# Order of the root, inverse and mean-subtraction steps in the feature-major layer norm, across ScalarE, VectorE and TensorE

A Trainium2 kernel in raw Bass, reviewed for correctness before it was run.

## The reference

~~~python
import jax, jax.numpy as jnp
from jax import lax
import numpy as np
D_MODEL = 1024
BATCH = 1
SEQ = 256
DEPTH = 2
DEC_BATCH = 8
DEC_SEQ = 8
PAST_LEN = 2048
PAGE_SIZE = 128
MIX_WIDTH = D_MODEL
A_WIDTH = MIX_WIDTH // 2
B_WIDTH = MIX_WIDTH - A_WIDTH
CHUNK_A = 128
A_HEADS = 4
A_HEAD_DIM = A_WIDTH // A_HEADS
B_EXPAND = 128
B_HEADS = B_WIDTH // B_EXPAND
B_DK = B_EXPAND
B_DV = B_WIDTH // B_HEADS
B_QK = B_HEADS * B_DK
CHUNK_B = 64
IN_COLS = 2 * A_WIDTH + 2 * B_QK + 2 * B_WIDTH
SPLITS = [A_WIDTH, 2 * A_WIDTH, 2 * A_WIDTH + B_QK, 2 * A_WIDTH + 2 * B_QK, 2 * A_WIDTH + 2 * B_QK + B_WIDTH]
D_FF = 2816
N_EXPERTS = 8
TOP_K = 2
N_DENSE = (DEPTH + 1) // 2
N_MOE = DEPTH // 2
ALPHA = (2.0 * DEPTH) ** 0.25
BETA = (8.0 * DEPTH) ** -0.25
LN_EPS = 1e-5
RMS_EPS = 1e-6
kernel_name = "hymba_gmlp_hgrn2_deepnorm_adaln_moe_step"
def layer_norm(x, w, b):
    xf = x.astype(jnp.float32)
    mu = jnp.mean(xf, -1, keepdims=True)
    var = jnp.mean(jnp.square(xf - mu), -1, keepdims=True)
    return ((xf - mu) * lax.rsqrt(var + LN_EPS) * w.astype(jnp.float32) + b.astype(jnp.float32)).astype(x.dtype)
def chunk_spatial_gate(u, vn, w_s, b_s):
    bsz, t_len = u.shape[:2]
    n_chunks = -(-t_len // CHUNK_A)
    pad = n_chunks * CHUNK_A - t_len
    vp = jnp.pad(vn, ((0, 0), (0, pad), (0, 0), (0, 0))).reshape(bsz, n_chunks, CHUNK_A, A_HEADS, A_HEAD_DIM)
    causal = jnp.tril(jnp.ones((CHUNK_A, CHUNK_A), bool))
    w = jnp.where(causal[None], w_s, 0)
    mixed = jnp.einsum('hts,bcshd->bcthd', w, vp) + b_s.T[None, None, :, :, None]
    mixed = mixed.reshape(bsz, n_chunks * CHUNK_A, A_HEADS, A_HEAD_DIM)[:, :t_len]
    return u * mixed
def hgrn2_chunked(q, k, logf, v, s0):
    bsz, t_len = q.shape[:2]
    c_len = CHUNK_B if t_len >= CHUNK_B else t_len
    n_chunks = -(-t_len // c_len)
    pad = n_chunks * c_len - t_len
    def prep(a):
        a = jnp.pad(a, ((0, 0), (0, pad), (0, 0), (0, 0)))
        return a.reshape(bsz, n_chunks, c_len, a.shape[2], a.shape[3]).transpose(1, 0, 3, 2, 4)
    qc, kc, gc, vc = prep(q), prep(k), prep(logf), prep(v)
    causal = jnp.tril(jnp.ones((c_len, c_len), bool))[:, :, None]
    def step(s, xs):
        qb, kb, gb, vb = xs
        bcum = jnp.cumsum(gb, axis=2)
        diff = bcum[:, :, :, None, :] - bcum[:, :, None, :, :]
        decay = jnp.exp(jnp.where(causal, diff, -jnp.inf))
        scores = jnp.einsum('bhtd,bhsd,bhtsd->bhts', qb, kb, decay)
        o = jnp.einsum('bhts,bhsv->bhtv', scores, vb) + jnp.einsum('bhtd,bhdv->bhtv', qb * jnp.exp(bcum), s)
        blast = bcum[:, :, -1:, :]
        s_new = jnp.exp(blast[:, :, 0, :])[..., None] * s + jnp.einsum('bhsd,bhsv->bhdv', kb * jnp.exp(blast - bcum), vb)
        return s_new, o
    s_fin, o = lax.scan(step, s0, (qc, kc, gc, vc))
    o = o.transpose(1, 0, 3, 2, 4).reshape(bsz, n_chunks * c_len, q.shape[2], v.shape[3])[:, :t_len]
    return o, s_fin
def token_mixer(h, s0, w_in, w_out, a_ln_w, a_ln_b, a_ws, a_bs, lb, b_norm_w):
    bsz, t_len, _ = h.shape
    proj = jnp.einsum('btd,de->bte', h, w_in)
    u, v, q, f, i, g = jnp.split(proj, SPLITS, axis=-1)
    u = jax.nn.gelu(u, approximate=False)
    vn = layer_norm(jax.nn.gelu(v, approximate=False), a_ln_w, a_ln_b)
    a_out = chunk_spatial_gate(u.reshape(bsz, t_len, A_HEADS, A_HEAD_DIM),
                               vn.reshape(bsz, t_len, A_HEADS, A_HEAD_DIM), a_ws, a_bs).reshape(bsz, t_len, A_WIDTH)
    lbh = lb.reshape(B_HEADS, B_DK)
    fg = lbh + (1.0 - lbh) * jax.nn.sigmoid(f.astype(jnp.float32).reshape(bsz, t_len, B_HEADS, B_DK))
    qq = jax.nn.silu(q.astype(jnp.float32)).reshape(bsz, t_len, B_HEADS, B_DK)
    ii = i.astype(jnp.float32).reshape(bsz, t_len, B_HEADS, B_DV)
    o, s_new = hgrn2_chunked(qq, 1.0 - fg, jnp.log(fg), ii, s0.astype(jnp.float32))
    o = o * lax.rsqrt(jnp.mean(o * o, -1, keepdims=True) + RMS_EPS) * b_norm_w.astype(jnp.float32)
    b_out = o.reshape(bsz, t_len, B_WIDTH) * jax.nn.silu(g.astype(jnp.float32))
    mix = jnp.concatenate([a_out, b_out.astype(h.dtype)], axis=-1)
    y = jnp.einsum('bte,ed->btd', mix, w_out)
    start = CHUNK_A * ((t_len - 1) // CHUNK_A)
    return y, s_new.astype(s0.dtype), vn[:, start:]
def swiglu(h, wg, wu, wd):
    return jnp.einsum('btf,fd->btd', jax.nn.silu(jnp.einsum('btd,df->btf', h, wg)) * jnp.einsum('btd,df->btf', h, wu), wd)
def moe_swiglu(h, w_router, e_gate, e_up, e_down):
    probs = jax.nn.softmax(jnp.einsum('btd,de->bte', h, w_router).astype(jnp.float32), axis=-1)
    top_v, top_i = lax.top_k(probs, TOP_K)
    top_v = top_v / jnp.sum(top_v, -1, keepdims=True)
    combine = jnp.sum(jax.nn.one_hot(top_i, N_EXPERTS, dtype=jnp.float32) * top_v[..., None], axis=-2)
    y = jnp.zeros_like(h)
    for e in range(N_EXPERTS):
        y = y + combine[..., e:e + 1].astype(h.dtype) * swiglu(h, e_gate[e], e_up[e], e_down[e])
    return y
def trunk(x, c, s_all, w_ada, b_ada, w_in, w_out, a_ln_w, a_ln_b, a_ws, a_bs, lb_all, b_norm_w,
          ln1_w, ln1_b, ln2_w, ln2_b, w_ff_gate, w_ff_up, w_ff_down, w_router, e_gate, e_up, e_down):
    c_act = jax.nn.silu(c)
    states, vrows = [], []
    for l in range(DEPTH):
        mod = jnp.einsum('bd,de->be', c_act, w_ada[l]) + b_ada[l]
        sh1, sc1, gt1, sh2, sc2, gt2 = [m[:, None, :] for m in jnp.split(mod, 6, axis=-1)]
        h = x * (1.0 + sc1) + sh1
        y, s_new, vn = token_mixer(h, s_all[l], w_in[l], w_out[l], a_ln_w[l], a_ln_b[l], a_ws[l], a_bs[l],
                                   lb_all[l], b_norm_w[l])
        x = layer_norm(ALPHA * x + gt1 * y, ln1_w[l], ln1_b[l])
        h = x * (1.0 + sc2) + sh2
        if l % 2 == 0:
            f_out = swiglu(h, w_ff_gate[l // 2], w_ff_up[l // 2], w_ff_down[l // 2])
        else:
            f_out = moe_swiglu(h, w_router[l // 2], e_gate[l // 2], e_up[l // 2], e_down[l // 2])
        x = layer_norm(ALPHA * x + gt2 * f_out, ln2_w[l], ln2_b[l])
        states.append(s_new)
        vrows.append(vn)
    return x, jnp.stack(states, axis=0), jnp.stack(vrows, axis=0)
def setup_inputs(seed: int = 0) -> dict:
    key = jax.random.key(seed)
    ks = jax.random.split(key, 32)
    def nrm(k, shape, scale):
        return jax.random.normal(k, shape, jnp.float32) * scale
    d = D_MODEL
    gate_offset = jnp.concatenate([jnp.zeros((2 * d,), jnp.float32), jnp.ones((d,), jnp.float32),
                                   jnp.zeros((2 * d,), jnp.float32), jnp.ones((d,), jnp.float32)])
    return {
        'x_prompt': nrm(ks[0], (BATCH, SEQ, d), 1.0),
        'x_sample': nrm(ks[1], (DEC_BATCH, DEC_SEQ, d), 1.0),
        'state_hgrn': nrm(ks[2], (DEPTH, DEC_BATCH, B_HEADS, B_DK, B_DV), 0.5),
        'c_prompt': nrm(ks[3], (BATCH, d), 1.0),
        'c_sample': nrm(ks[4], (DEC_BATCH, d), 1.0),
        'w_ada': nrm(ks[5], (DEPTH, d, 6 * d), 0.2 * d ** -0.5),
        'b_ada': nrm(ks[6], (DEPTH, 6 * d), 0.02) + gate_offset,
        'w_in': nrm(ks[7], (DEPTH, d, IN_COLS), d ** -0.5),
        'w_out': nrm(ks[8], (DEPTH, MIX_WIDTH, d), BETA * MIX_WIDTH ** -0.5),
        'a_ln_w': 1.0 + nrm(ks[9], (DEPTH, A_WIDTH), 0.02),
        'a_ln_b': nrm(ks[10], (DEPTH, A_WIDTH), 0.02),
        'a_ws': nrm(ks[11], (DEPTH, A_HEADS, CHUNK_A, CHUNK_A), CHUNK_A ** -0.5),
        'a_bs': 1.0 + nrm(ks[12], (DEPTH, A_HEADS, CHUNK_A), 0.02),
        'lb_logits': nrm(ks[13], (DEPTH, B_QK), 0.5),
        'b_norm_w': 1.0 + nrm(ks[14], (DEPTH, B_DV), 0.02),
        'ln1_w': 1.0 + nrm(ks[15], (DEPTH, d), 0.02),
        'ln1_b': nrm(ks[16], (DEPTH, d), 0.02),
        'ln2_w': 1.0 + nrm(ks[17], (DEPTH, d), 0.02),
        'ln2_b': nrm(ks[18], (DEPTH, d), 0.02),
        'w_ff_gate': nrm(ks[19], (N_DENSE, d, D_FF), d ** -0.5),
        'w_ff_up': nrm(ks[20], (N_DENSE, d, D_FF), d ** -0.5),
        'w_ff_down': nrm(ks[21], (N_DENSE, D_FF, d), BETA * D_FF ** -0.5),
        'w_router': nrm(ks[22], (N_MOE, d, N_EXPERTS), d ** -0.5),
        'e_gate': nrm(ks[23], (N_MOE, N_EXPERTS, d, D_FF), d ** -0.5),
        'e_up': nrm(ks[24], (N_MOE, N_EXPERTS, d, D_FF), d ** -0.5),
        'e_down': nrm(ks[25], (N_MOE, N_EXPERTS, D_FF, d), BETA * D_FF ** -0.5),
    }
def reference(x_prompt, x_sample, state_hgrn, c_prompt, c_sample, w_ada, b_ada, w_in, w_out, a_ln_w, a_ln_b,
              a_ws, a_bs, lb_logits, b_norm_w, ln1_w, ln1_b, ln2_w, ln2_b, w_ff_gate, w_ff_up, w_ff_down,
              w_router, e_gate, e_up, e_down):
    p = jax.nn.softmax(lb_logits.astype(jnp.float32), axis=0)
    lb_all = jnp.cumsum(p, axis=0) - p[0:1]
    weights = (w_ada, b_ada, w_in, w_out, a_ln_w, a_ln_b, a_ws, a_bs, lb_all, b_norm_w,
               ln1_w, ln1_b, ln2_w, ln2_b, w_ff_gate, w_ff_up, w_ff_down, w_router, e_gate, e_up, e_down)
    s_prompt0 = jnp.zeros((DEPTH, x_prompt.shape[0], B_HEADS, B_DK, B_DV), state_hgrn.dtype)
    y_prompt, state_hgrn_prompt, chunkv_prompt = trunk(x_prompt, c_prompt, s_prompt0, *weights)
    y_sample, state_hgrn_sample, chunkv_sample = trunk(x_sample, c_sample, state_hgrn, *weights)
    return (y_prompt, y_sample, state_hgrn_prompt, state_hgrn_sample, chunkv_prompt, chunkv_sample)
_drawn_inputs = setup_inputs
def setup_inputs(seed=0):
    import zlib
    import numpy as np
    out = dict(_drawn_inputs(seed))
    spreads = {}
    factors = {'a_ln_w': 8.018, 'a_ln_b': 8.204, 'a_bs': 4.836, 'b_norm_w': 6.038}
    for name, (base, spread) in spreads.items():
        noise = np.random.default_rng([zlib.crc32(name.encode()), seed]).standard_normal(out[name].shape)
        drawn = base * np.exp(spread * noise) if base else spread * noise
        out[name] = __import__('jax').numpy.asarray(drawn.astype(out[name].dtype))
    for name, factor in factors.items():
        out[name] = (out[name] * factor).astype(out[name].dtype)
    return out
~~~

## The kernel before

This version passed the check below.

Parts that the change does not touch are left out, as marked.

~~~python
from contextlib import ExitStack
import concourse.bass as bass
from concourse import mybir
ALU = mybir.AluOpType
ACT = mybir.ActivationFunctionType
AX = mybir.AxisListType
F32 = mybir.dt.float32
F32R = mybir.dt.float32r
I32 = mybir.dt.int32
P = 128
class Signal:
    def __init__(self, sem, per=1, base=0):
        self.sem, self.per, self.base = sem, per, base
    def at(self, turn, i=0):
        return turn * self.per + (self.base + i + 1)
def hybrid_trunk(nc, x_prompt, x_sample, state_hgrn, c_prompt, c_sample, w_ada, b_ada, w_in, w_out,
                 a_ln_w, a_ln_b, a_ws, a_bs, lb_logits, b_norm_w, ln1_w, ln1_b, ln2_w, ln2_b,
                 w_ff_gate, w_ff_up, w_ff_down, w_router, e_gate, e_up, e_down,
                 y_prompt, y_sample, st_prompt, st_sample, chunkv_prompt, chunkv_sample):
    D = x_prompt.shape[2]
    TP = x_prompt.shape[1]
    NB, DS = x_sample.shape[0], x_sample.shape[1]
    TS = NB * DS
    T = TP + TS
    DEPTH = w_ada.shape[0]
    KD = D // P
    H = a_ws.shape[1]
    AW = H * P
    NE = w_router.shape[2]
    DFF = w_ff_gate.shape[2]
    ALPHA = (2.0 * DEPTH) ** 0.25
    LN_EPS, RMS_EPS = 1e-5, 1e-6
    NM = 6 * KD
    NC = 1 + NB
    TILES = [(0, P), (P, P), (TP, TS)]
    NT = len(TILES)
    VTILES = [(0, 0, P), (1, P, P), (2, TP, TS)]
    H2 = [(half, t) for half in range(2) for t in range(NT)]
    OUT_BANK = (0, 1, 2, 4, 6, 5)
    POOL_OUT = (0, 1)
    CW = 256
    SLOT = KD * CW
    NFC = DFF // CW
    LEVELS = [64, 32, 16, 8, 4, 2, 1]
    NL = len(LEVELS) + 1
    assert TP == 2 * P and D == NFC * 0 + KD * P and DEPTH == 2 and DFF % CW == 0 and DS == 8
    WIN_ORDER = [6, 7, 4, 5, 8, 9, 2, 3, 0, 1, 10, 11]
    ADA_A = 2 * KD * P // CW
    NADA = 6 * D // CW
    NWIN = len(WIN_ORDER)
    NWO = D // CW
    RAW, SPL = 4, 3
    FFN_ORDER = [("gate", 0), ("up", 0)]
# ... lines 54 to 56 left out
    EB = [(c0, min(512, DFF - c0)) for c0 in range(0, DFF, 512)]
    NEB = len(EB)
    parts = [w // CW for _, w in EB]
    MOE_ORDER = []
# ... lines 61 to 72 left out
    MOE_AT = {key: i for i, key in enumerate(MOE_ORDER)}
    NR = len(MOE_ORDER)
# ... lines 75 to 78 left out
    NSPLIT = len(split_keys)
    NALL = DEPTH * NADA
    GROUPS = {(0, 1): 1, (0, 3): 1, (0, 5): 1, (1, 0): 1}
# ... lines 82 to 87 left out
    LATE = 6
    NEARLY = NALL - 2 * LATE
# ... lines 90 to 118 left out
    RAW_USES = times[:RAW]
    MOE_RAW0 = ring
    assert NR % SPL == 0 and NR % RAW == 0 and all(w % CW == 0 for _, w in EB)
    with ExitStack() as ctx:
        def sb(name, shape, dt=F32, c=ctx):
            return c.enter_context(nc.sbuf_tensor(name, shape, dt))
        def signal(name, per=1, base=0):
            return Signal(ctx.enter_context(nc.semaphore(name)), per, base)
# ... lines 127 to 137 left out
        lower_e = sb("lower_e", [P, NE, NE])
        eps = sb("eps", [P, 3])
        cT = sb("cT", [P, KD, 32])
        NV = NM + 4 * KD + H + 1
# ... lines 142 to 147 left out
        wide = sb("wide", [P, 2 * CW])
        nmean = wide[:, 0:T]
        w_rt = sb("w_rt", [P, KD, NE])
        V_ADA, V_LN1W, V_LN1B, V_LN2W, V_LN2B = 0, NM, NM + KD, NM + 2 * KD, NM + 3 * KD
        V_LB, V_BN = NM + 4 * KD, NM + 4 * KD + H
# ... lines 153 to 157 left out
        with ExitStack() as c1:
# ... lines 159 to 166 left out
            S = sb("S", [P, H, T], c=c1)
# ... lines 168 to 181 left out
            D_, Z = ze[:, 0], ze[:, 1]
# ... lines 183 to 187 left out
        with ExitStack() as c2:
# ... lines 189 to 196 left out
            G = sb("G", [P, NT, NE, P], F32R, c=c2)
# ... lines 198 to 225 left out
        with ExitStack() as c5:
# ... lines 227 to 229 left out
            GT = sb("GT", [P, T], F32R, c=c5)
        xg_hi, xg_lo = ([a[i] for a in (xg0, xg1)] for i in range(2))
        banks = ctx.enter_context(nc.psum_tensor("bank", [P, 8, 512], F32))
# ... lines 233 to 262 left out
        NEV = 4 * H + 4 * NT
# ... lines 264 to 311 left out
        stat_mm = signal("stat_mm", 2 * 3)
        stat_act = signal("stat_act", 2 * 5)
        stat_dve = signal("stat_dve", 2 * 2)
        less_mean = signal("less_mean", 2 * 3)
        xn_ready = signal("xn_ready", 8)
# ... lines 317 to 325 left out
        d_read = signal("d_read", KD)
        d_added = signal("d_added", KD)
        rt_mm = signal("rt_mm")
        rt_row = signal("rt_row")
        rt_T = signal("rt_T")
        spread_ready = signal("spread_ready", 2)
        rt_sub = signal("rt_sub")
        rt_exp = signal("rt_exp")
        sel_ready = signal("sel_ready")
        pos_mm = signal("pos_mm")
        rounds_ready = signal("rounds_ready")
        h2_T = signal("h2_T")
        h2_hi = signal("h2_hi")
        h2_lo = signal("h2_lo")
        G_ready = signal("G_ready", 2)
        posm_moved = signal("posm_moved")
        NF = KD // 2
        gx_mm = signal("gx_mm", NE // 2 * NF)
        xg_hi_ready = signal("xg_hi_ready", NE // 2 * NF)
        xg_lo_ready = signal("xg_lo_ready", NE // 2 * NF)
        w_used = signal("w_used", NR)
        e_silu = signal("e_silu", NE * NEB)
        ea_ready = signal("ea_ready", NE * NEB)
        eT_mm = signal("eT_mm", NE * NEB)
        ea_hi = signal("ea_hi", NE * NEB)
        ea_lo = signal("ea_lo", NE * NEB)
        yw_hi = signal("yw_hi", 2 * NE)
        yw_lo = signal("yw_lo", 2 * NE)
        GT_mm = signal("GT_mm", NE)
        GT_read = signal("GT_read", NE)
        wsl_ready = signal("wsl_ready", NE)
        sc_mm = signal("sc_mm", NE * KD)
        sc_read = signal("sc_read", NE * KD, base=1)
        flushed = signal("flushed", 2)
        x_added = signal("x_added", KD, base=KD)
        fin_in = signal("fin_in")
        out_T = signal("out_T", 2)
        f_var = signal("f_var")
        f_sd = signal("f_sd")
        f_scaled = signal("f_scaled")
        f_rs = signal("f_rs")
        f_by_rs = signal("f_by_rs")
        out_done = [signal(f"out_done{i}") for i in range(2 * NT)]
        outs = signal("outs")
        TQ = T // 4
        LN_SUM = 1.0 / (32.0 * D)
        QUARTER_SUMS, MEAN_SUMS, ROOT_ROWS = range(3)
        SUMS_COPIED, MEAN_SQUARED, MEAN_COPIED, ROOTED, ROOT_COPIED = range(5)
        VARIANCE, INVERSE = range(2)
        block = ctx.enter_context(nc.Block())
        def tiled(ap):
            return ap.rearrange("(k p) n -> p k n", p=P)
        def chunk_source(kind, l, c):
            if kind == "ada":
                return tiled(w_ada[l])[:, c % 2 * KD // 2:(c % 2 + 1) * KD // 2, c // 2 * 2 * CW:(c // 2 + 1) * 2 * CW]
            if kind == "win":
                return tiled(w_in[l])[:, :, c * CW:(c + 1) * CW]
            if kind == "wout":
                return tiled(w_out[l])[:, :, c * CW:(c + 1) * CW]
            if kind == "gate":
                return tiled(w_ff_gate[0])[:, :, c * CW:(c + 1) * CW]
            if kind == "up":
                return tiled(w_ff_up[0])[:, :, c * CW:(c + 1) * CW]
            return tiled(w_ff_down[0])[:, 2 * c:2 * c + 2, :]
        def slot_as(slot, kind):
            if kind == "down":
                return slot.rearrange("p (j n) -> p j n", n=D)
            return slot.rearrange("p (k n) -> p k n", n=2 * CW if kind == "ada" else CW)
        def expert_source(e, kind, b, i):
            c0, w = EB[b]
            if kind == "down":
                return tiled(e_down[0, e])[:, c0 // P + 2 * i:c0 // P + 2 * i + 2, :]
            k0, nk = i * KD // parts[b], KD // parts[b]
            return tiled((e_gate if kind == "gate" else e_up)[0, e])[:, k0:k0 + nk, c0:c0 + w]
        def expert_slot(buf, s, kind, b):
            n = D if kind == "down" else EB[b][1]
            return buf[:, s, :].rearrange("p (k n) -> p k n", n=n)
        def moe_raw(i):
            return (MOE_RAW0 + i) % RAW
        def raw_slot(s):
            if s < RAW:
                return raw[:, s, :]
            return st[:].rearrange("p a b v -> p (a b v)") if s == RAW else kdsp[:]
        @block.sync
        def _(sp):
            def load(key, s, old):
                if old and old[0] == "ada":
                    sp.wait_ge(ada_used.sem, old[1] + 1)
                elif old:
                    sp.wait_ge(lo_ready.sem, old[1] + 1)
                what = ("ada",) + divmod(key[1], NADA) if key[0] == "ada" else split_keys[key[1]]
                sp.dma_start(slot_as(raw_slot(s), what[0]), chunk_source(*what)).then_inc(raw_in[s].sem, 16)
            sp.dma_start(crow[0:1, :], c_prompt).then_inc(crow_in.sem, 16)
            sp.dma_start(crow[1:NC, :], c_sample).then_inc(crow_in.sem, 16)
            for n in range(4):
# ... lines 421 to 455 left out
        def _(pool):
# ... lines 457 to 491 left out
            link(pool.affine_select(out=lower_e[:], in_=ones[:, 0:NE * NE].rearrange("p (i j) -> p i j", j=NE),
                                    compare_op=ALU.is_ge, fill=0.0, base=-1, pattern=[[1, NE], [-1, NE]],
                                    channel_multiplier=0))
            link(pool.memset(eps[:, 0:1], LN_EPS))
            link(pool.memset(eps[:, 2:3], 32.0 * 32.0 * LN_EPS))
            pool.memset(eps[:, 1:2], RMS_EPS).then_inc(consts.sem, 1)
            def minus_mean(l, i):
                pool.wait_ge(stat_act.sem, stat_act.at(l, 5 * i + MEAN_COPIED))
                pool.wait_ge(sq_ready.sem, sq_ready.at(l, KD * i + KD - 1))
                pool.wait_ge(dev_ready.sem, dev_ready.at(l, KD * i + KD - 1))
# ... lines 502 to 557 left out
            pool.wait_ge(GT_mm.sem, rounds * NE)
            link(pool.tensor_tensor(ln_rows[:, 0, 0:1], eps[:, 0:1], eps[:, 1:2], ALU.add))
            pool.dma_start(ln_rows[:, 0, :], ln2_w[DEPTH - 1].partition_broadcast(P)).then_inc(fin_in.sem, 16)
            pool.dma_start(ln_rows[:, 1, :], ln2_b[DEPTH - 1].partition_broadcast(P)).then_inc(fin_in.sem, 16)
# ... lines 562 to 597 left out
        TOP_K = 2
        MW = P + 2 * NE
        NROWS = 7 * DEPTH + 1
# ... lines 601 to 603 left out
        def _(pe):
# ... lines 605 to 676 left out
                                            wh[:, kk, :], wl[:, kk, :], kk == 0, kk == KD - 1, w_moves=True)
                        else:
                            cols = slice(m * P, (m + 1) * P)
                            last = split_mm(b[:, 0:T], act_hi[:, kk, :], act_lo[:, kk, :],
                                            wh[:, kk, cols], wl[:, kk, cols], kk == 0, kk == KD - 1)
                    last.then_inc(proj.sem, 1)
                    n_proj[0] += 1
                    ada_group(l, w, m)
                    if (l, w, m) == (0, NWIN - 1, 0):
                        ada_turn()
            def level(l, i):
                if i < NL - 1:
                    pe.wait_ge(Z_ready.sem, Z_ready.at(l, i))
                if i:
                    pe.wait_ge(P_read.sem, P_read.at(l, i - 1))
                a, b = (Z, Z) if i < NL - 1 else (k, q)
                small = i == NL - 1 or LEVELS[i] < DS
                for t, t0, n in VTILES[:3 if small else 2]:
                    for h in range(H):
                        last = pe.matmul(bank[3 + t][0:n, h * P:h * P + n], a[:, h, t0:t0 + n], b[:, h, t0:t0 + n],
                                         start=True, stop=True)
                last.then_inc(lvl_done.sem, 1)
            def shift(l, i):
                pe.wait_ge(z_ready.sem, z_ready.at(l, KD * i))
                pe.matmul(sum_banks(i)[0][:, 0:T], ones[:], xT[:, 0, :], start=True, stop=True).then_inc(sh_mm.sem, 1)
            def pair_sums(l, i, m):
                a = sum_banks(i)[0]
                if m == 0:
                    pe.wait_ge(sh_ready.sem, sh_ready.at(l, i))
                pe.wait_ge(dev_ready.sem, dev_ready.at(l, KD * i + m + 1))
                pe.wait_ge(sq_ready.sem, sq_ready.at(l, KD * i + m + 1))
                first, end = m == 0, m == KD - 2
                for j in range(2):
                    pe.matmul(a[32 * j:32 * j + 32, 0:T], ones[:, 0:32], xT[:, m + j, :], start=first, stop=end)
                for j in range(2):
                    last = pe.matmul(a[64 + 32 * j:96 + 32 * j, 0:T], ones[:, 0:32], lnx[:, j, :], start=first, stop=end)
                    last.then_inc(sq_used.sem, 1)
            def statistics(l, i):
                a, b = sum_banks(i)
                pe.wait_ge(stat_act.sem, stat_act.at(l, 5 * i + SUMS_COPIED))
                for c, rs in ((a, slice(0, 64)), (b, slice(64, 128))):
                    for j in range(4):
                        last = pe.matmul(c[32 * j:32 * j + 32, 0:TQ], ones[rs, 0:32], lnx[rs, 0, TQ * j:TQ * (j + 1)],
                                         start=True, stop=True)
                last.then_inc(stat_mm.sem, 1)
                pe.matmul(bank[3][:, 0:T], ones[0:64, :], lnx[0:64, 0, :], start=True, stop=True).then_inc(stat_mm.sem, 1)
            def spread_root(l, i):
                pe.wait_ge(stat_dve.sem, stat_dve.at(l, 2 * i + INVERSE))
                for j in range(4):
                    js = slice(32 * j, 32 * j + 32)
                    last = pe.matmul(bank[1 + j][:, 512 - TQ:512], ones[js, :], nmean[js, 0:TQ],
                                     start=True, stop=True)
                last.then_inc(stat_mm.sem, 1)
            def turn_x(n):
                t, t0, nt = VTILES[n // 2]
                if n == 0:
                    pe.wait_ge(x_in.sem, 16 * 2)
                if n >= 2:
                    pe.wait_ge(first_read.sem, n)
                for kk in range(4):
                    f0 = (4 * (n % 2) + kk) * P
                    last = pe.transpose(bank[1 + n % 2][:, kk * nt:(kk + 1) * nt], xtok[0:nt, t, f0:f0 + P],
                                        ident[0:nt, 0:nt])
                last.then_inc(first_T.sem, 1)
            pe.wait_ge(consts.sem, 1)
            pe.wait_ge(crow_silu.sem, 1)
            for kk in range(KD):
                last = pe.transpose(bank[3][:, kk * NC:(kk + 1) * NC], crow[:, kk * P:(kk + 1) * P], ident[0:NC, 0:NC])
            last.then_inc(first_T.sem, 1)
            pe.wait_ge(first_read.sem, 1)
            for i in range(ADA_A):
                ada(i)
                if 3 <= i < 6:
                    turn_x(2 * (i - 3))
                    turn_x(2 * (i - 3) + 1)
                if i == 5:
                    pe.wait_ge(rows_in.sem, 16 * NROWS)
                    for l in range(DEPTH):
                        last = pe.transpose(bank[4][:, l * NV:(l + 1) * NV], vrow[:, l, :], ident[0:NV, 0:NV])
                    last.then_inc(first_T.sem, 1)
            ada_turn()
            for l in range(DEPTH):
                for w in range(NWIN):
                    if w == 0:
                        win_first(l)
                    elif w > 1:
                        win(l, w)
                    if w == 2:
                        pe.wait_ge(prep_in.sem, 16 * 4 * (l + 1))
                        if l:
                            pe.wait_ge(ada_sum.sem, NALL // 2)
                        for h in range(H):
                            last = pe.transpose(bank[7][:, h * P:(h + 1) * P], ws[:, h, :], ident[:])
                        last.then_inc(ws_T.sem, 1)
                    if w == 4:
# ... lines 772 to 781 left out
                for t, t0, n in VTILES:
                    if t == 2:
                        pe.wait_ge(proj_read.sem, proj_read.at(l, NEV - 1))
                    b = bank[(6, 7, 1)[t]]
                    bias = bsr[:] if t < 2 else bsr[:, :, 0:DS].unsqueeze(2).to_broadcast([1, H, NB, DS])
                    pe.matmul(b[:, 0:H * n], ones[0:1, :], bias, start=True, stop=False)
                    for h in range(H):
                        last = pe.matmul(b[:, h * n:(h + 1) * n], vtok[0:n, t, h * P:(h + 1) * P],
# ... lines 790 to 1131 left out
                    last.then_inc(out_T.sem, 1)
            for m in range(KD):
                pe.wait_ge(x_added.sem, rounds * KD + (m + 1))
                for t in range(2 if m in (4, 5) else NT):
                    turn_out(m, t)
                if m == 5:
                    turn_out(4, 2)
                    turn_out(5, 2)
        @block.scalar
        def _(act):
            links = [0]
            def link(ins):
                links[0] += 1
                ins.then_inc(act_link.sem, 1)
                act.wait_ge(act_link.sem, links[0])
            done = [0]
            def make_hi(upto):
                while done[0] <= min(upto, NSPLIT - 1):
                    i = done[0]
                    slot = loaded(act, ("w", i))
                    if i >= SPL:
                        act.wait_ge(*chunk_end(split_keys[i - SPL]))
                    act.activation(w_hi[:, i % SPL, :], slot, ACT.Copy).then_inc(hi_ready.sem, 1)
                    done[0] += 1
            def ada_rows(i):
                p, half = divmod(i, 2)
                if half == 0:
                    return
                act.wait_ge(ada_used.sem, i + 1)
                if p:
                    act.wait_ge(ada_T.sem, p)
                act.activation(ada_wide(p), bank[ada_bank(p)][:, :], ACT.Copy).then_inc(ada_row.sem, 1)
            def squares(l, i, m):
                if m == 0:
                    act.wait_ge(sh_mm.sem, sh_mm.at(l, i))
                    act.activation(lnx[:, 2, :], sum_banks(i)[0][:, 0:T], ACT.Copy, scale=1.0 / P).then_inc(sh_ready.sem, 1)
                    act.activation(warm[:], eps[:, 0:1], ACT.Sqrt)
                act.wait_ge(dev_ready.sem, dev_ready.at(l, KD * i + m))
                if m >= 2:
                    act.wait_ge(sq_used.sem, sq_used.at(l, KD * i + m - 2))
                act.activation(lnx[:, m % 2, :], xT[:, m, :], ACT.Square).then_inc(sq_ready.sem, 1)
            def deviation(l, i):
                a = sum_banks(i)[0]
                act.wait_ge(sq_used.sem, sq_used.at(l, KD * i + KD - 1))
                act.activation(lnx[:, 0, :], a[:, 0:T], ACT.Copy).then_inc(stat_act.sem, 1)
                act.wait_ge(stat_mm.sem, stat_mm.at(l, 3 * i + QUARTER_SUMS))
                act.activation(lnx[:, 2, 0:TQ], a[:, 0:TQ], ACT.Square, scale=LN_SUM).then_inc(stat_act.sem, 1)
                act.wait_ge(stat_mm.sem, stat_mm.at(l, 3 * i + MEAN_SUMS))
                act.activation(lnx[:, 3, :], bank[3][:, 0:T], ACT.Copy, scale=LN_SUM).then_inc(stat_act.sem, 1)
                act.wait_ge(stat_dve.sem, stat_dve.at(l, 2 * i + VARIANCE))
                act.activation(nmean[:, 0:TQ], nmean[:, 0:TQ], ACT.Sqrt, scale=32.0 * 32.0, bias=eps[:, 2:3]).then_inc(stat_act.sem, 1)
                act.wait_ge(stat_mm.sem, stat_mm.at(l, 3 * i + ROOT_ROWS))
                act.activation(nmean.rearrange("p (j t) -> p j t", j=4), banks[:, 1:5, 512 - TQ:512], ACT.Copy).then_inc(stat_act.sem, 1)
            def tokens_high(i):
                half, t = H2[i]
                act.wait_ge(h2_T.sem, i + 1)
                act.activation(tok_hi[:, t, 512 * half:512 * half + 512], bank[1 + i % 4][:, :], ACT.Copy).then_inc(h2_hi.sem, 1)
            def modulated(l, i, out):
                sh, sc = 3 * KD * i, 3 * KD * i + KD
                for a in range(4):
                    if (l, i) == (0, 0):
                        act.wait_ge(mod_read.sem, mod_read.at(0, 0))
                    else:
                        act.wait_ge(xn_ready.sem, xn_ready.at(l if i else l - 1, 4 * (1 - i) + a))
                    if i and a == 0:
                        act.wait_ge(sp_out.sem, 16 * (l + 1))
                        act.wait_ge(cv_out.sem, 32 * (l + 1))
                        for s_ in st_out:
                            act.wait_ge(s_.sem, 16 * (l + 1))
                    for kk in (2 * a, 2 * a + 1):
                        last = act.activation(out[:, kk, 0:TP], xT[:, kk, 0:TP], ACT.Identity, scale=modT[:, sc + kk, 0:1],
                                              bias=modT[:, sh + kk, 0:1])
                    last.then_inc(hp_ready.sem, 1)
                    if (l, i) != (DEPTH - 1, 1):
                        ks = slice(2 * a, 2 * a + 2)
                        act.wait_ge(hp_ready.sem, hp_ready.at(l, 4 * i + a))
                        act.wait_ge(hs_ready.sem, hs_ready.at(l, 4 * i + a))
                        act.activation(act_hi[:, ks, :], out[:, ks, :], ACT.Copy).then_inc(h_hi.sem, 1)
                        if (l, i, a) == (0, 0, 0):
                            make_hi(1)
                    elif a >= 2:
                        tokens_high(a - 2)
            def expert_hi(rd, first, upto):
                for i in range(first, min(upto, NR - 1) + 1):
                    s = moe_raw(i)
                    act.wait_ge(raw_in[s].sem, rd * (16 * NR // RAW) + 16 * (RAW_USES[s] + i // RAW + 1))
                    if i >= SPL:
                        act.wait_ge(w_used.sem, w_used.at(rd, i - SPL))
                    act.activation(w_hi[:, (NSPLIT + i) % SPL, :], raw[:, s, :], ACT.Copy).then_inc(hi_ready.sem, 1)
            act.wait_ge(crow_in.sem, 16 * 2)
            act.activation(crow[:], crow[:], ACT.Silu).then_inc(crow_silu.sem, 1)
            for i in range(6):
                ada_rows(i)
            act.wait_ge(vec_ready.sem, 1)
            act.activation(lt[:, 2:4, :], lt[:, 0:2, :], ACT.Exp).then_inc(lt_exp.sem, 1)
            ada_rows(6)
            ada_rows(7)
            make_hi(0)
            evs = [0]
            for l in range(DEPTH):
# ... lines 1232 to 1236 left out
                for w in range(NWIN):
# ... lines 1238 to 1274 left out
                    if w == 9:
                        act.wait_ge(v_var.sem, v_var.at(l))
                        act.activation(vmv[:, :, 2], vmv[:, :, 1], ACT.Sqrt, bias=eps[:, 0:1]).then_inc(v_sd.sem, 1)
                act.wait_ge(D_ready.sem, D_ready.at(l, NL - 1))
                act.activation(D_[:], D_[:], ACT.Exp).then_inc(E_ready.sem, 1)
# ... lines 1280 to 1291 left out
                def root(i):
                    n = VTILES[2 * i][2]
                    ts = slice(2 * i, 2 * i + 2 - i)
                    act.wait_ge(osum_ready.sem, osum_ready.at(l, i))
                    act.activation(ms[0:n, ts, :], ms[0:n, ts, :], ACT.Sqrt, scale=1.0 / P, bias=eps[0:n, 1:2]).then_inc(osd_ready.sem, 1)
                def mixed(t):
                    _, t0, n = VTILES[t]
                    act.wait_ge(ob_ready.sem, ob_ready.at(l, t))
                    act.activation(act_hi[:, H:2 * H, t0:t0 + n], ug[:, H:2 * H, t0:t0 + n], ACT.Copy).then_inc(mix_hi.sem, 1)
                def keep_state(h):
                    act.wait_ge(qs_mm.sem, qs_mm.at(l, h))
                    for b in range(NB):
                        c0 = TP + (b + 1) * DS - 1
                        last = act.activation(states[h][:, b, :], states[h][:, b, :], ACT.Copy, scale=fe[:, h, c0:c0 + 1])
                    last.then_inc(st_kept.sem, 1)
                make_hi(base)
# ... lines 1308 to 1378 left out
            def weighted(rd, e):
# ... lines 1380 to 1382 left out
                for half in range(2):
                    act.activation(y_hi[:, 512 * half:512 * half + 512], bank[5 + half][:, :], ACT.Copy,
                                   scale=wslot[:, e:e + 1]).then_inc(yw_hi.sem, 1)
            def experts(rd):
                act.wait_ge(sc_read.sem, rd * (NE * KD) + 1)
# ... lines 1388 to 1438 left out
            with act.Fori(0, rounds) as rd:
                experts(rd)
            act.activation(warm[:], eps[:, 0:1], ACT.Sqrt)
            act.wait_ge(f_var.sem, 1)
            act.activation(fmv[:, :, 2], fmv[:, :, 1], ACT.Sqrt, bias=eps[:, 0:1]).then_inc(f_sd.sem, 1)
            act.wait_ge(f_rs.sem, 1)
            for n in POOL_OUT:
                half, t = H2[n]
                nt = VTILES[t][2]
                cols = slice(512 * half, 512 * half + 512)
                act.wait_ge(f_scaled.sem, n + 1)
                act.activation(xtok[0:nt, t, cols], xtok[0:nt, t, cols], ACT.Copy, scale=fmv[0:nt, t, 3:4]).then_inc(f_by_rs.sem, 1)
        @block.vector
        def _(dve):
            links = [0]
            def link(ins):
                links[0] += 1
                ins.then_inc(dve_link.sem, 1)
                dve.wait_ge(dve_link.sem, links[0])
            done = [0]
            def make_lo(upto):
                while done[0] <= min(upto, NSPLIT - 1):
                    i = done[0]
                    dve.wait_ge(hi_ready.sem, i + 1)
                    dve.tensor_tensor(w_lo[:, i % SPL, :], raw_slot(landed["w", i][0]),
                                      w_hi[:, i % SPL, :].bitcast(F32), ALU.subtract).then_inc(lo_ready.sem, 1)
                    done[0] += 1
            def expert_lo(rd, first, upto):
                for i in range(first, min(upto, NR - 1) + 1):
                    s, r = moe_raw(i), (NSPLIT + i) % SPL
                    dve.wait_ge(hi_ready.sem, rd * NR + (NSPLIT + i + 1))
                    dve.tensor_tensor(w_lo[:, r, :], raw[:, s, :], w_hi[:, r, :].bitcast(F32),
                                      ALU.subtract).then_inc(lo_ready.sem, 1)
            def per_seq(m0, n=KD):
                return modT[:, m0:m0 + n, 1:NC].unsqueeze(3).to_broadcast([P, n, NB, DS])
            def samples(ap):
                return ap.rearrange("p k (b s) -> p k b s", s=DS)
            def center(l, i, m):
                if m == 0:
                    dve.wait_ge(sh_ready.sem, sh_ready.at(l, i))
                dve.wait_ge(z_ready.sem, z_ready.at(l, KD * i + m))
                dve.tensor_tensor(xT[:, m, :], xT[:, m, :], lnx[:, 2, :], ALU.subtract).then_inc(dev_ready.sem, 1)
            def quarter(row, a):
                return row.unsqueeze(1).to_broadcast([P, 2, T])
            def minus_mean(l, i, a):
                ks = slice(2 * a, 2 * a + 2)
                link(dve.tensor_tensor(xT[:, ks, :], xT[:, ks, :], quarter(lnx[:, 3, :], a), ALU.subtract))
            def deviation(l, i):
                dve.wait_ge(dev_ready.sem, dev_ready.at(l, KD * i + KD - 1))
                dve.wait_ge(stat_act.sem, stat_act.at(l, 5 * i + MEAN_SQUARED))
                dve.wait_ge(stat_mm.sem, stat_mm.at(l, 3 * i + QUARTER_SUMS))
                dve.scalar_tensor_tensor(nmean[:, 0:TQ], sum_banks(i)[1][:, 0:TQ], LN_SUM, lnx[:, 2, 0:TQ], ALU.mult,
                                         ALU.subtract).then_inc(stat_dve.sem, 1)
                dve.wait_ge(stat_act.sem, stat_act.at(l, 5 * i + MEAN_COPIED))
                minus_mean(l, i, 0)
                dve.wait_ge(stat_act.sem, stat_act.at(l, 5 * i + ROOTED))
                dve.reciprocal(nmean[:, 0:TQ], nmean[:, 0:TQ]).then_inc(stat_dve.sem, 1)
                dve.wait_ge(stat_act.sem, stat_act.at(l, 5 * i + ROOT_COPIED))
            def normalise(l, i, a):
                ks = slice(2 * a, 2 * a + 2)
                if a:
                    dve.wait_ge(less_mean.sem, less_mean.at(l, 3 * i + a - 1))
                dve.tensor_tensor(xT[:, ks, :], xT[:, ks, :], quarter(nmean[:], a), ALU.mult).then_inc(xn_ready.sem, 1)
                dve.wait_ge(xn_ready.sem, xn_ready.at(l, 4 * i + a))
            def modulate(l, i, out):
                sh, sc = 3 * KD * i, 3 * KD * i + KD
                def low(a):
                    ks = slice(2 * a, 2 * a + 2)
                    dve.wait_ge(h_hi.sem, h_hi.at(l, 4 * i + a))
                    dve.tensor_tensor(act_lo[:, ks, :], out[:, ks, :], act_hi[:, ks, :].bitcast(F32),
                                      ALU.subtract).then_inc(h_lo.sem, 1)
                if i:
                    dve.wait_ge(sp_out.sem, 16 * (l + 1))
                    for s_ in st_out:
                        dve.wait_ge(s_.sem, 16 * (l + 1))
                for a in range(4):
                    ks = slice(2 * a, 2 * a + 2)
                    if (l, i) != (0, 0):
                        normalise(l if i else l - 1, 1 - i, a)
                    link(dve.tensor_tensor(samples(out[:, ks, TP:T]), samples(xT[:, ks, TP:T]), per_seq(sc + 2 * a, 2), ALU.mult))
                    dve.tensor_tensor(samples(out[:, ks, TP:T]), samples(out[:, ks, TP:T]), per_seq(sh + 2 * a, 2),
                                      ALU.add).then_inc(hs_ready.sem, 1)
                    if (l, i) == (0, 0) and a < 2:
                        make_lo(a)
                    if a and (l, i) != (DEPTH - 1, 1):
                        low(a - 1)
                if (l, i) != (DEPTH - 1, 1):
                    low(3)
                if (l, i) == (DEPTH - 1, 1):
                    return
                dve.wait_ge(hp_ready.sem, hp_ready.at(l, 4 * i + 3))
                if (l, i) == (0, 0):
                    return
                src, w0 = (l, 0) if i else (l - 1, 2 * KD)
                for kk in range(KD):
                    last = dve.tensor_scalar(xT[:, kk, :], xT[:, kk, :], lnA[:, src, w0 + kk:w0 + kk + 1],
                                             lnA[:, src, w0 + KD + kk:w0 + KD + kk + 1], ALU.mult, ALU.add)
                last.then_inc(x_ready.sem, 1)
                dve.wait_ge(x_ready.sem, x_ready.at(src, 1 - i))
            def modulation(l, part):
                a, b = (0, 2 * KD) if part == 0 else (2 * KD, NM)
                dve.wait_ge(ada_sum.sem, l * (NADA // 2) + b * P // (2 * CW))
                bias = vecT[:, l, V_ADA + a:V_ADA + b].unsqueeze(2).to_broadcast([P, b - a, NC])
                link(dve.tensor_tensor(modT[:, a:b, :], bank[0][:, a * NC:b * NC].rearrange("p (m c) -> p m c", c=NC), bias, ALU.add))
                sc = 4 * KD if part else KD
                ins = dve.tensor_scalar(modT[:, sc:sc + KD, :], modT[:, sc:sc + KD, :], 1.0, None, ALU.add)
                if (l, part) != (0, 0):
                    link(ins)
                    src, w0 = (l, V_LN1W) if part else (l - 1, V_LN2W)
                    w, b = (vecT[:, src, w0 + KD * j:w0 + KD * (j + 1)].unsqueeze(2).to_broadcast([P, KD, NC]) for j in range(2))
                    scale, shift = modT[:, sc:sc + KD, :], modT[:, sc - KD:sc, :]
                    link(dve.tensor_tensor(fold[:], scale, b, ALU.mult))
                    link(dve.tensor_tensor(shift, shift, fold[:], ALU.add))
                    ins = dve.tensor_tensor(scale, scale, w, ALU.mult)
                ins.then_inc(mod_read.sem, 1)
                dve.wait_ge(mod_read.sem, mod_read.at(l, part))
            def add_gated(m, b, gt, ready, read):
                dve.scalar_tensor_tensor(xT[:, m, 0:TP], b[:, 0:TP], modT[:, gt + m, 0:1], xT[:, m, 0:TP], ALU.mult, ALU.add)
                tmp = nmean[:, m % 2 * TS:(m % 2 + 1) * TS]
                dve.tensor_tensor(tmp.rearrange("p (b s) -> p b s", s=DS), b[:, TP:T].rearrange("p (b s) -> p b s", s=DS),
                                  modT[:, gt + m, 1:NC].unsqueeze(2).to_broadcast([P, NB, DS]), ALU.mult).then_inc(*read)
# ... lines 1560 to 1593 left out
            link(dve.tensor_tensor(lt[:, 5, :], lt[:, 2, :], lt[:, 3, :], ALU.add))
            link(dve.reciprocal(lt[:, 5, :], lt[:, 5, :]))
            link(dve.tensor_tensor(lt[:, 2:4, :], lt[:, 2:4, :], lt[:, 5:6, :].to_broadcast([P, 2, H]), ALU.mult))
            link(dve.tensor_tensor(lt[:, 3, :], lt[:, 2, :], lt[:, 3, :], ALU.add))
# ... lines 1598 to 1600 left out
            for l in range(DEPTH):
# ... lines 1602 to 1617 left out
                for w in range(NWIN):
# ... lines 1619 to 1679 left out
                    if w == 9:
                        dve.wait_ge(v_sd.sem, v_sd.at(l))
                        link(dve.reciprocal(vmv[:, :, 3], vmv[:, :, 2]))
                    if w in (9, 10, 11):
                        t, t0, n = VTILES[w - 9]
# ... lines 1685 to 1725 left out
                def inverse(i):
                    n = VTILES[2 * i][2]
                    ts = slice(2 * i, 2 * i + 2 - i)
                    dve.wait_ge(osd_ready.sem, osd_ready.at(l, i))
                    link(dve.reciprocal(rs[0:n, ts, 0:H], ms[0:n, ts, :]))
                def scaled(t):
                    n = VTILES[t][2]
# ... lines 1733 to 1895 left out
            link(dve.tensor_reduce(red[:, 1, :], lg[:, 1], AX.X, ALU.add))
            link(dve.reciprocal(red[:, 2, :], red[:, 1, :]))
            link(dve.tensor_tensor(lg[:, 1], lg[:, 1], over_e(2), ALU.mult))
            link(dve.tensor_tensor(lg[:, 4], lg[:, 1], sel, ALU.mult))
            link(dve.tensor_reduce(red[:, 3, :], lg[:, 4], AX.X, ALU.add))
            link(dve.reciprocal(red[:, 4, :], red[:, 3, :]))
            link(dve.tensor_tensor(comb, lg[:, 4], over_e(4), ALU.mult))
            dve.wait_ge(pos_mm.sem, 1)
# ... lines 1904 to 2063 left out
            for i, (half, t) in enumerate(H2):
# ... lines 2065 to 2068 left out
                if i == 0:
                    dve.wait_ge(f_sd.sem, 1)
                    dve.reciprocal(fmv[:, :, 3], fmv[:, :, 2]).then_inc(f_rs.sem, 1)
            dve.wait_ge(f_rs.sem, 1)
            for i, (half, t) in enumerate(H2):
# ... lines 2074 to 2080 left out
_INS = ['x_prompt', 'x_sample', 'state_hgrn', 'c_prompt', 'c_sample', 'w_ada', 'b_ada', 'w_in', 'w_out', 'a_ln_w', 'a_ln_b',
        'a_ws', 'a_bs', 'lb_logits', 'b_norm_w', 'ln1_w', 'ln1_b', 'ln2_w', 'ln2_b', 'w_ff_gate', 'w_ff_up', 'w_ff_down',
        'w_router', 'e_gate', 'e_up', 'e_down']
_OUTS = [((1, 256, 1024), 'float32'), ((8, 8, 1024), 'float32'), ((2, 1, 4, 128, 128), 'float32'),
         ((2, 8, 4, 128, 128), 'float32'), ((2, 1, 128, 512), 'float32'), ((2, 8, 8, 512), 'float32')]
def kernel(**inputs):
# ... lines 2087 to 2092 left out
    for name in _INS:
        a = _np.ascontiguousarray(inputs[name])
        arrays[f"in_{name}_dram"] = a
        args.append(nc.dram_tensor(f"in_{name}_dram", a.shape, _mybir.dt.from_np(a.dtype), kind="ExternalInput").ap())
    for i, (shape, dtype) in enumerate(_OUTS):
        dt = _mybir.dt.from_np(_np.dtype(dtype))
        args.append(nc.dram_tensor(f"out_{i}_dram", shape, dt, kind="ExternalOutput").ap())
# ... lines 2100 to 2103 left out
~~~

## The change

The layer norm's critical path runs variance, square root, reciprocal, spread of the root by matmul, then the multiply. The change moves ScalarE's square root ahead of its copy of the mean row, and VectorE's reciprocal ahead of its first mean subtraction, so that TensorE can spread the inverse root earlier. The step names of `stat_act` are renumbered to the new order. `spread_root` gains its own wait on the mean copy, because it writes a bank which that copy reads.

~~~diff
--- before.py
+++ after.py
@@ -369,9 +369,9 @@
         outs = signal("outs")
         TQ = T // 4
         LN_SUM = 1.0 / (32.0 * D)
         QUARTER_SUMS, MEAN_SUMS, ROOT_ROWS = range(3)
-        SUMS_COPIED, MEAN_SQUARED, MEAN_COPIED, ROOTED, ROOT_COPIED = range(5)
+        SUMS_COPIED, MEAN_SQUARED, ROOTED, MEAN_COPIED, ROOT_COPIED = range(5)
         VARIANCE, INVERSE = range(2)
         block = ctx.enter_context(nc.Block())
         def tiled(ap):
             return ap.rearrange("(k p) n -> p k n", p=P)
@@ -720,8 +720,9 @@
                                          start=True, stop=True)
                 last.then_inc(stat_mm.sem, 1)
                 pe.matmul(bank[3][:, 0:T], ones[0:64, :], lnx[0:64, 0, :], start=True, stop=True).then_inc(stat_mm.sem, 1)
             def spread_root(l, i):
+                pe.wait_ge(stat_act.sem, stat_act.at(l, 5 * i + MEAN_COPIED))
                 pe.wait_ge(stat_dve.sem, stat_dve.at(l, 2 * i + INVERSE))
                 for j in range(4):
                     js = slice(32 * j, 32 * j + 32)
                     last = pe.matmul(bank[1 + j][:, 512 - TQ:512], ones[js, :], nmean[js, 0:TQ],
@@ -1175,12 +1176,12 @@
                 act.wait_ge(sq_used.sem, sq_used.at(l, KD * i + KD - 1))
                 act.activation(lnx[:, 0, :], a[:, 0:T], ACT.Copy).then_inc(stat_act.sem, 1)
                 act.wait_ge(stat_mm.sem, stat_mm.at(l, 3 * i + QUARTER_SUMS))
                 act.activation(lnx[:, 2, 0:TQ], a[:, 0:TQ], ACT.Square, scale=LN_SUM).then_inc(stat_act.sem, 1)
+                act.wait_ge(stat_dve.sem, stat_dve.at(l, 2 * i + VARIANCE))
+                act.activation(nmean[:, 0:TQ], nmean[:, 0:TQ], ACT.Sqrt, scale=32.0 * 32.0, bias=eps[:, 2:3]).then_inc(stat_act.sem, 1)
                 act.wait_ge(stat_mm.sem, stat_mm.at(l, 3 * i + MEAN_SUMS))
                 act.activation(lnx[:, 3, :], bank[3][:, 0:T], ACT.Copy, scale=LN_SUM).then_inc(stat_act.sem, 1)
-                act.wait_ge(stat_dve.sem, stat_dve.at(l, 2 * i + VARIANCE))
-                act.activation(nmean[:, 0:TQ], nmean[:, 0:TQ], ACT.Sqrt, scale=32.0 * 32.0, bias=eps[:, 2:3]).then_inc(stat_act.sem, 1)
                 act.wait_ge(stat_mm.sem, stat_mm.at(l, 3 * i + ROOT_ROWS))
                 act.activation(nmean.rearrange("p (j t) -> p j t", j=4), banks[:, 1:5, 512 - TQ:512], ACT.Copy).then_inc(stat_act.sem, 1)
             def tokens_high(i):
                 half, t = H2[i]
@@ -1488,12 +1489,12 @@
                 dve.wait_ge(stat_act.sem, stat_act.at(l, 5 * i + MEAN_SQUARED))
                 dve.wait_ge(stat_mm.sem, stat_mm.at(l, 3 * i + QUARTER_SUMS))
                 dve.scalar_tensor_tensor(nmean[:, 0:TQ], sum_banks(i)[1][:, 0:TQ], LN_SUM, lnx[:, 2, 0:TQ], ALU.mult,
                                          ALU.subtract).then_inc(stat_dve.sem, 1)
+                dve.wait_ge(stat_act.sem, stat_act.at(l, 5 * i + ROOTED))
+                dve.reciprocal(nmean[:, 0:TQ], nmean[:, 0:TQ]).then_inc(stat_dve.sem, 1)
                 dve.wait_ge(stat_act.sem, stat_act.at(l, 5 * i + MEAN_COPIED))
                 minus_mean(l, i, 0)
-                dve.wait_ge(stat_act.sem, stat_act.at(l, 5 * i + ROOTED))
-                dve.reciprocal(nmean[:, 0:TQ], nmean[:, 0:TQ]).then_inc(stat_dve.sem, 1)
                 dve.wait_ge(stat_act.sem, stat_act.at(l, 5 * i + ROOT_COPIED))
             def normalise(l, i, a):
                 ks = slice(2 * a, 2 * a + 2)
                 if a:
~~~

## The check

The check is the build for the chip, then a run in the instruction-level simulator with its race detector on. The run must end, and the outputs must be finite and agree with the reference within bounds. The ways it can end:

A. it passes
B. a data race: two accesses to the same memory (SBUF, PSUM or DRAM) that nothing orders, a PSUM bank conflict among them
C. a semaphore race: a wait that different increments can meet, or an increment or clear that is not ordered with a wait and can change what the wait sees
D. deadlock or hang: instructions wait on each other for ever, whether the build finds the cycle, the simulator stops, or the run times out
E. NaN or inf turns up in an output or on the way
F. wrong values: finite, but they differ from the reference by more than the check allows
G. a read of memory that was never written or still holds another tile's data, or an access out of bounds
H. the build refuses the kernel: no space, an operand or instruction that the hardware rules do not allow, or a check of the builder such as low-precision accumulation
I. the chip stops the program with an error

## The review, before the run

**Counts.** `stat_act` has `per` 10, and `deviation` still makes five increments per norm. In program order they are now SUMS_COPIED, MEAN_SQUARED, ROOTED, MEAN_COPIED, ROOT_COPIED, which matches the new `range(5)`. For l=0, i=0 the values are 1 to 5, and for i=1 they are 6 to 10. ScalarE makes every increment and completes in order, so each value names one instruction. Every visible wait uses the names, GpSimd's `minus_mean` included, so renumbering carries through. `stat_dve` still goes VARIANCE, INVERSE. `stat_mm` is untouched.

**PSUM bank 3 (least trusted place).** T = 320 and TQ = 80. `statistics` writes `bank[3][:, 0:T]`, and ScalarE reads it for MEAN_COPIED. `spread_root` then writes `bank[1 + j][:, 512 - TQ:512]`, so j=2 writes bank 3, columns 432 to 511.
- The columns are disjoint, but the Trainium skill's page on PSUM makes a collision a matter of bank and quadrant, so order is still required.
- Before, INVERSE followed ROOTED, which followed MEAN_COPIED, so the INVERSE wait covered the read. Now INVERSE can arrive while the mean copy is still running.
- The new `pe.wait_ge(stat_act.sem, stat_act.at(l, 5 * i + MEAN_COPIED))` closes this with value 4 or 9 plus 10·l.

**Other banks under `spread_root`.** ScalarE's read of `a[:, 0:TQ]` is MEAN_SQUARED, which precedes MEAN_COPIED. VectorE's read of `sum_banks(i)[1]` is VARIANCE, which is counted before INVERSE. Both are ordered before the write.

**`nmean[:, 0:TQ]`.** The chain is VectorE write (VARIANCE), ScalarE root in place after `stat_dve ... VARIANCE`, VectorE reciprocal after ROOTED, TensorE read after INVERSE, and ScalarE overwrite of all of `nmean` after ROOT_ROWS. Each step has a semaphore, and the reciprocal no longer has unrelated work in front of it.

**`lnx[:, 3, :]`.** ScalarE writes it at MEAN_COPIED. VectorE's `minus_mean(l, i, 0)` and GpSimd's `minus_mean` both wait on that name. The next norm's write is ordered behind their reads through `less_mean`, the `link` and `xn_ready`.

**`lnx[:, 2, 0:TQ]`.** ScalarE's square is read by the VARIANCE instruction after the MEAN_SQUARED wait. ScalarE waits on VARIANCE before anything later.

**`xT[:, 0:2, :]`.** INVERSE no longer implies that VectorE's first mean subtraction is done. TensorE reads only `nmean` and `ones` in `spread_root`, and ROOT_COPIED touches only `banks` and `nmean`. `normalise` for a=0 follows the linked subtraction on VectorE itself. `modulated` waits on `xn_ready`. Nothing visible used INVERSE as a token for `xT`. Earlier readers of `xT` in `pair_sums` and `squares` precede SUMS_COPIED, hence MEAN_COPIED.

**Deadlock.**
- ScalarE's root needs VARIANCE. VARIANCE needs MEAN_SQUARED, QUARTER_SUMS and `dev_ready`, all issued earlier.
- The reciprocal needs only ROOTED.
- The mean copy needs MEAN_SUMS, which `statistics` issues straight after the quarter sums without waiting on the root.
- `spread_root` needs INVERSE and MEAN_COPIED, and neither depends on it.
- ROOT_COPIED comes last on both engines. No cycle exists.

**Numerics.** The operands, scale 1024 and bias `eps[:, 2:3]` are unchanged, so values match the earlier version. `ACT.Sqrt` already ran between copies. No shapes, dtypes or allocations move, and no read precedes its first write.

**Remaining doubt.** The call sites of `statistics` and `spread_root` are not shown. TensorE work between them that touches bank 3 on the strength of INVERSE or ROOTED would now be unordered. No shown line does this, and work after `spread_root` is covered by its new wait.

Chances: A 94%, B 3%, C 0.5%, D 1%, E 0.3%, F 0.7%, G 0.3%, H 0.1%, I 0.1%.

Forecast: A

## The result

The version passed the check. It also gave the right result on a Trainium2 chip.

## An earlier try

An earlier version of this change failed with a data race:

~~~text
PsumBankConflict: PSUM bank conflict (core 0): PE WRITE(bank) and the earlier Activation READ(bank) both use PSUM bank 3, partitions 0-31, and nothing orders them: the earlier instruction is Activation instruction #149 and engine PE is only synchronized with Activation instructions through #148. Two engines may not access one 2048-byte PSUM bank within the same 32-partition quadrant at the same time, reads included and whether or not their bytes overlap (here partitions 0-127 on Activation and 0-127 on PE): the bank is one single-ported RAM per partition and the hardware does not arbitrate. On trn2 the NEFF runs to completion and NRT reports TRAINIUM_NC_ERROR_TYPE_PSUM_COLLISION (NRT_EXEC_COMPLETED_WITH_ERR, code 1004), a colliding read can return corrupted data and a colliding Activation or DVE write is mostly dropped; measured for every pairing of a PE write, an Activation read or write and a DVE read or write in one block, clean across quadrants and across banks. Order the two with a semaphore wait, or put them on different banks. (neuron-cc's scheduler fences such pairs, in a pass concourse does not run; Tile serializes the accesses to each PSUM bank.)
[cut]
~~~

From that version to this one:

~~~diff
--- before.py
+++ after.py
@@ -715,18 +715,19 @@
                 a, b = sum_banks(i)
                 pe.wait_ge(stat_act.sem, stat_act.at(l, 5 * i + SUMS_COPIED))
                 for c, rs in ((a, slice(0, 64)), (b, slice(64, 128))):
                     for j in range(4):
                         last = pe.matmul(c[32 * j:32 * j + 32, 0:TQ], ones[rs, 0:32], lnx[rs, 0, TQ * j:TQ * (j + 1)],
                                          start=True, stop=True)
                 last.then_inc(stat_mm.sem, 1)
                 pe.matmul(bank[3][:, 0:T], ones[0:64, :], lnx[0:64, 0, :], start=True, stop=True).then_inc(stat_mm.sem, 1)
             def spread_root(l, i):
+                pe.wait_ge(stat_act.sem, stat_act.at(l, 5 * i + MEAN_COPIED))
                 pe.wait_ge(stat_dve.sem, stat_dve.at(l, 2 * i + INVERSE))
                 for j in range(4):
                     js = slice(32 * j, 32 * j + 32)
                     last = pe.matmul(bank[1 + j][:, 512 - TQ:512], ones[js, :], nmean[js, 0:TQ],
                                      start=True, stop=True)
                 last.then_inc(stat_mm.sem, 1)
             def turn_x(n):
                 t, t0, nt = VTILES[n // 2]
                 if n == 0:
~~~

## Which parts matter

Each of these was run through the same check:

- the change without its part at lines 724 to 724 (from `pe.wait_ge(stat_dve.sem, stat_dve.at(l, 2 * i + INVERSE))`) of the kernel before: failed with a data race ("PsumBankConflict: PSUM bank conflict (core 0): PE WRITE(bank) and the earlier Activation READ(bank) both use PSUM bank 3, partitions 0-31, and nothing orders them: the earlier instruction is Activation instruction #149 and engine PE is only synchronized with Activation instructions through #148. Two engines may not access one 2048-byte PSUM bank within the same 32-partition quadrant at the same time, reads included and whether or not their bytes overlap (here partitions 0-127 on Activation and 0-127 on PE): the bank is one single-ported RAM per partition")
- the change without its part at lines 1179 to 1182 (from `act.wait_ge(stat_mm.sem, stat_mm.at(l, 3 * i + MEAN_SUMS))`) of the kernel before: failed with a data race ("RaceCondition: Single-core race (core 0) / READ(wide) without proper synchronization with prior op WRITE(wide) which is Activation instruction #149, but this READ is only synchronized with Activation instructions through #148. / Prior Instruction I-11951 : ACT Activation wait:S[stat_dve]>=1 out=[dt.float32@wide_set:[[512, 128], [1, 80]]] in=[dt.float32@wide_set:[[512, 128], [1, 80]], dt.float32@eps_set+2:[[3, 128], [1, 1]], 1024, 0] func=ActivationFunctionType.Sqrt  update:S[stat_act]++1")
- the change without its part at lines 1492 to 1495 (from `dve.wait_ge(stat_act.sem, stat_act.at(l, 5 * i + MEAN_COPIED))`) of the kernel before: passed the check

## Why

**Bank 3, the riskiest place.** ScalarE's mean copy reads `bank[3][:, 0:T]`. The j=2 trip of `spread_root` writes `bank[1 + j][:, 512 - TQ:512]`, which is bank 3. With T = 320 and TQ = 80 the columns do not meet (0 to 319 against 432 to 511), but the race detector judges a conflict by bank and quadrant.

Before the change this write needed no wait of its own. ScalarE copied the mean before it took the root, VectorE's reciprocal waited for both, and `spread_root` waited for INVERSE. The change makes ScalarE take the root first and VectorE invert straight after ROOTED, so INVERSE no longer implies MEAN_COPIED.

The line `pe.wait_ge(stat_act.sem, stat_act.at(l, 5 * i + MEAN_COPIED))` restores that order directly. The run without it, and the earlier try that lacked it, failed with the same conflict. TensorE was ordered behind ScalarE through #148 and the bank read was #149, which fits a root at #148 and the mean copy just behind it.

**The names and the order of ScalarE's instructions.** `stat_act` is a counter, so a name is only a position. With the new `range(5)`, ROOTED is value 3 and MEAN_COPIED value 4 in the norm l=0, i=0. ScalarE must therefore issue the root third.

The run that kept the renumbering but left ScalarE in the old order shows what goes wrong otherwise. Value 3 is then produced by the mean copy. The tool names the root as #149, a write of `wide`, and finds a read ordered only through #148. The root's printed wait, `S[stat_dve]>=1`, is `stat_dve.at(0, VARIANCE)`, so this is l=0, i=0. The message as printed does not name the reader. By the code it is the reciprocal of `nmean[:, 0:TQ]`, since `nmean` is a slice of `wide` and the reciprocal waits for ROOTED.

The reverse slip, moving ScalarE's instructions with the old names, would let GpSimd's `minus_mean` pass on the root's increment, with the mean copy into `lnx[:, 3, :]` still to come (not run). VectorE's own `minus_mean`, in the new order, would still follow the reciprocal's wait, which the mean copy's increment would then meet.

**VectorE's order.** The run that kept the old VectorE order passed. There the reciprocal still follows the wait for MEAN_COPIED, and the later wait for ROOTED is already met. This part is thus a scheduling choice. By the code it takes this part together with ScalarE's reorder to take MEAN_COPIED out of INVERSE: with the old VectorE order the new wait in `spread_root` should be redundant (that combination not run).

**`nmean` in place.** The variance write, root, reciprocal, matmul read and final overwrite are chained by VARIANCE, ROOTED, INVERSE and ROOT_ROWS. Those four links are kept; the mean copy no longer comes ahead of the root, nor the first subtraction ahead of the reciprocal, and the matmul read now also waits for MEAN_COPIED.

**No cycle.** ScalarE's mean copy needs MEAN_SUMS, which `statistics` issues right after the quarter sums without waiting for the root. `statistics` must run before `spread_root`, because the variance needs QUARTER_SUMS. So when TensorE waits for MEAN_COPIED, everything that wait needs from TensorE has already been issued.

**Not settled.** The call sites of `statistics` and `spread_root` and the rest of GpSimd's `minus_mean` are not printed; the pass vouches for them. No timing is shown, so whether the reorder saves time is open.

## On a chip

A simulator pass leaves open how ScalarE's square root, a table approximation with a loose error budget by the Trainium skill's page on ScalarE activation LUTs, compares with the simulator's own; nothing shown says how the simulator computes it. The version did give the right result on a Trainium2 chip, which settles that one outcome but not the time saved.

## The review in hindsight

The forecast was right. The deciding step was the bank 3 paragraph: "Now INVERSE can arrive while the mean copy is still running." It traced the old transitive order, saw that the reorder breaks it, refused to accept disjoint columns as safe, and showed that the new wait closes the gap, with its values. The run without that wait failed at exactly this place.

The count paragraph also carried weight. It checked ScalarE's program order against the new `range(5)`, and the run with ScalarE's order left old failed for that mismatch.

One claim went further than the printed code: "The next norm's write is ordered behind their reads through `less_mean`, the `link` and `xn_ready`." Most of GpSimd's `minus_mean` is left out, so its half of that order could only be inferred. The review also did not note that it takes both reorders to strip MEAN_COPIED from INVERSE. It traced the old cover through ScalarE's order, while VectorE's own wait for MEAN_COPIED ahead of the reciprocal gave the same cover.

## What to carry to other kernels

When two steps of one engine are swapped, list every access on another engine that was ordered through the old order of those steps, and give it its own wait where that cover is gone. Check PSUM by bank and quadrant, since two engines' accesses to disjoint columns of one bank still conflict within a quadrant. Where a counting semaphore gives names to positions, the names and the producer's program order must change together.
